# A change to a kernel

A Trainium2 kernel in Tile. Each change is traced through the code before it is run; then its result is given, and at the end why.

## The inputs

From the reference program:

~~~python
D_MODEL = 1024
BATCH = 1
SEQ = 1024
DEPTH = 1
CHUNK = 64
Q_BLOCK = 128
SB_HEADS = 8
SB_HEAD_DIM = 64
SB_WIDTH = SB_HEADS * SB_HEAD_DIM
HG_HEADS = 4
HG_HEAD_DIM = 128
HG_WIDTH = HG_HEADS * HG_HEAD_DIM
N_BRANCH = 2
D_FF = 4 * D_MODEL
IN_COLS = 3 * SB_WIDTH + 4 * HG_WIDTH + N_BRANCH * D_MODEL
EPS = 1e-6
kernel_name = "hybrid_stickbreak_hgrn2_gated_merge"
_drawn_inputs = setup_inputs
def setup_inputs(seed: int = 0) -> dict:
    key = jax.random.key(seed)
    ks = jax.random.split(key, 14)
    f32 = jnp.float32
    def nrm(k, shape, fan_in):
        return jax.random.normal(k, shape, f32) * (fan_in ** -0.5)
    return {
        "x": jax.random.normal(ks[0], (BATCH, SEQ, D_MODEL), f32),
        "norm1_g": 1.0 + 0.05 * jax.random.normal(ks[1], (DEPTH, D_MODEL), f32),
        "w_in": nrm(ks[2], (DEPTH, D_MODEL, IN_COLS), D_MODEL),
        "b_gate": 0.05 * jax.random.normal(ks[3], (DEPTH, N_BRANCH * D_MODEL), f32),
        "lb_logits": 0.5 * jax.random.normal(ks[4], (DEPTH + 1, HG_WIDTH), f32),
        "hg_norm_g": 1.0 + 0.05 * jax.random.normal(ks[5], (DEPTH, HG_WIDTH), f32),
        "w_o_sb": nrm(ks[6], (DEPTH, SB_WIDTH, D_MODEL), SB_WIDTH),
        "w_o_hg": nrm(ks[7], (DEPTH, HG_WIDTH, D_MODEL), HG_WIDTH),
        "w_out": nrm(ks[8], (DEPTH, D_MODEL, D_MODEL), D_MODEL),
        "norm2_g": 1.0 + 0.05 * jax.random.normal(ks[9], (DEPTH, D_MODEL), f32),
        "w_ff1": nrm(ks[10], (DEPTH, D_MODEL, D_FF), D_MODEL),
        "w_ff2": nrm(ks[11], (DEPTH, D_FF, D_MODEL), D_FF),
        "final_g": 1.0 + 0.05 * jax.random.normal(ks[12], (D_MODEL,), f32),
    }
def setup_inputs(seed=0):
    import zlib
    import numpy as np
    out = dict(_drawn_inputs(seed))
    spreads = {}
    factors = {'b_gate': 6.422, 'lb_logits': 2.921, 'hg_norm_g': 3.533}
    for name, (base, spread) in spreads.items():
        noise = np.random.default_rng([zlib.crc32(name.encode()), seed]).standard_normal(out[name].shape)
        drawn = base * np.exp(spread * noise) if base else spread * noise
        out[name] = __import__('jax').numpy.asarray(drawn.astype(out[name].dtype))
    for name, factor in factors.items():
        out[name] = (out[name] * factor).astype(out[name].dtype)
    return out
~~~

## The kernel

This version passes the check below. Parts that the changes do not touch are left out, as marked.

~~~python
from collections import deque
from contextlib import ExitStack
import concourse.bass as bass
import concourse.tile as tile
from concourse import mybir
from concourse._compat import with_exitstack
from concourse.masks import make_identity
F32 = mybir.dt.float32
F32R = mybir.dt.float32r
I32 = mybir.dt.int32
U8 = mybir.dt.uint8
AF = mybir.ActivationFunctionType
# ... lines 13 to 50 left out
):
# ... lines 52 to 75 left out
    def half(name, dt=F32):
# ... lines 77 to 84 left out
    lanes = {"main": Lane(), "fill": Lane()}
    cur = ["main"]
    def after(ins, earlier):
        if earlier is not None and earlier.ins is not ins.ins:
            tc.add_manual_dep(ins.ins, earlier.ins.name, NOSYNC, reason="issue order")
        return ins
# ... lines 91 to 99 left out
    def pe(ins):
        lane = lanes[cur[0]]
        for g in lane.gates:
            after(ins, g)
# ... lines 104 to 110 left out
    def load(dst, src):
        last_load[0] = after(nc.sync.dma_start(dst, src), last_load[0])
    last_lo, attended, silu = [None], [None], [None]
    turns = {"on": False, "act": None, "dve": None}
    def in_turn(engine, ins):
        if turns["on"]:
            after(ins, turns[engine])
# ... lines 118 to 120 left out
    def hi_copy(dst, src):
        hi_last[0] = after(in_turn("act", nc.scalar.copy(dst, src)), hi_behind[0])
    def lo_sub(dst, src, hi):
        return in_turn(
            "dve",
            nc.vector.tensor_tensor(out=dst, in0=src, in1=hi.bitcast(F32), op=ALU.subtract),
        )
    def hi_lo(h, l, src):
        hi_copy(h, src)
        return lo_sub(l, src, h)
# ... lines 131 to 176 left out
    def lower_bounds():
# ... lines 178 to 180 left out
        for j in range(2):
            nc.vector.tensor_tensor(
# ... lines 183 to 185 left out
                op=ALU.subtract,
# ... lines 187 to 220 left out
    def token_rstd(src, name, scr):
        ssq = small.tile([P, 1], F32, tag="ssq1", name=f"{name}_ss", bufs=4)
        in_turn(
            "act", after(nc.scalar.activation(scr, src, AF.Square, accum_out=ssq), last_evac[0])
        )
        return inv_rms(ssq, 1, 1.0 / D, name)
    class Acts:
        def __init__(self, name):
            self.name = name
            self.t = {}
        def make(self, half, kp):
            self.t[half, kp] = (
                slot(f"{self.name}h{half}{kp}", F32R),
                slot(f"{self.name}l{half}{kp}", F32R),
            )
            return self.t[half, kp]
        def mov(self, kt, half):
            h, l = self.t[half, kt // 2]
            c = (kt % 2) * 512
            return h[:, c : c + 512], l[:, c : c + 512]
        def stat(self, kt, tb):
# ... lines 242 to 248 stand in the diff
                banks[kt] = bank(f"xnt{half}{kt}_{b0}")[:, 0 : n * P]
            open_block("main")
            transpose(
                banks[kt][:, b * P : (b + 1) * P],
                xt[4 * half + b0 + b][:, kt * P : (kt + 1) * P],
            )
        ahead = 6 if between else 0
        for kt in range(ahead):
            turn_block(kt, 0)
        if between:
            between()
        for kt in range(KT):
            hi, lo = acts.t.get((half, kt // 2)) or acts.make(half, kt // 2)
            cs = slice(kt % 2 * 512 + b0 * P, kt % 2 * 512 + (b0 + n) * P)
# ... lines 263 to 268 stand in the diff
            in_turn(
                "dve",
                nc.vector.scalar_tensor_tensor(
                    out=lo[:, cs],
                    in0=pb,
                    scalar=g,
                    in1=hi[:, cs].bitcast(F32),
                    op0=ALU.mult,
                    op1=ALU.subtract,
                ),
            )
    class Quads:
        def __init__(self):
            self.raw, self.hl, self.s1 = {}, {}, []
        @staticmethod
        def part(t, pr, n):
            return t.rearrange("p (k t) -> p k t", k=2)[:, :, pr * P : (pr + n) * P]
        def fill(self, q, b0, src, name):
            for kp in range(KT // 2):
                if b0 == 0:
                    self.raw[q, kp] = slot(f"{name}q{q}{kp}")
                pb = bank(f"{name}t{q}{b0}{kp}")
                open_block("fill")
                for j in range(2):
                    for b in range(2):
                        kt, c = 2 * kp + j, 2 * j + b
                        transpose(
                            pb[:, c * P : (c + 1) * P],
                            src[4 * q + b0 + b][:, kt * P : (kt + 1) * P],
                        )
                last_evac[0] = after(
                    nc.scalar.copy(
                        self.part(self.raw[q, kp], b0, 2), pb.rearrange("p (k t) -> p k t", k=2)
                    ),
                    last_evac[0],
                )
                if q == 0:
                    self.split(1 + kp // 2, kp % 2, self.raw[q, kp], b0, 2)
        def split(self, i, kp, src, pr=0, n=4):
            if (i, kp) not in self.hl:
                self.hl[i, kp] = tuple(slot(f"sq{n_}{i}{kp}", F32R) for n_ in "hl")
            h, l = (self.part(t, pr, n) for t in self.hl[i, kp])
            self.last_lo = hi_lo(h, l, self.part(src, pr, n))
        def sums(self, pr, n, first=True, then=True):
            r = self.raw
            def tt(out, a, b, op):
                after(
                    nc.vector.tensor_tensor(
                        out=self.part(out, pr, n),
                        in0=self.part(a, pr, n),
                        in1=self.part(b, pr, n),
                        op=op,
                    ),
                    self.last_lo,
                )
            for kp in range(2):
                if pr == 0 and first:
                    self.s1.append(slot(f"sq1{kp}"))
                if first:
                    tt(self.s1[kp], r[1, kp], r[1, kp + 2], ALU.add)
                    tt(r[1, kp], r[0, kp], r[1, kp], ALU.subtract)
                    tt(r[0, kp], self.s1[kp], r[0, kp], ALU.subtract)
            for kp in range(2):
                if then:
                    tt(r[0, kp + 2], r[0, kp + 2], r[0, kp], ALU.subtract)
        def sum_form(self, i):
# ... lines 335 to 342 left out
            for kp in range(2):
                self.split(i, kp, src[kp])
# ... lines 345 to 348 left out
    class Unit:
        late = False
        roomy = ()
# ... lines 352 to 359 left out
        def load(self, upto=None):
            self.raw = self.raw or []
            for i, dmas in list(enumerate(self.pieces))[len(self.raw) : upto]:
                if i in self.roomy:
                    r = slot(f"{self.name}r{i}")
                else:
                    r = wpool.tile([P, 1024], F32, tag="raw", name=f"{self.name}r{i}")
                for lo_c, n, src in dmas:
                    kt = src.shape[1]
                    dst = r.rearrange("p (k c) -> p k c", k=kt)
                    load(dst[:, :, lo_c : lo_c + n], src)
                self.raw.append(r)
        def split(self, upto=None):
            self.load(upto)
            self.hl = self.hl or []
            for i, r in list(enumerate(self.raw))[len(self.hl) : upto]:
                if self.wide:
                    h = slot(f"{self.name}h{i}", F32R)
                    l = slot(f"{self.name}l{i}", F32R)
                else:
                    h = wpool.tile([P, 1024], F32R, tag="whi", name=f"{self.name}h{i}")
                    l = wpool.tile([P, 1024], F32R, tag="wlo", name=f"{self.name}l{i}")
                lo = after(after(hi_lo(h, l, r), last_lo[0]), attended[0])
                if self.name == "wf1":
                    after(lo, silu[0])
                self.hl.append((h, l))
# ... lines 386 to 391 left out
    class Stream:
        def __init__(self, eager=False):
            self.eager = eager
            self.jobs = []
            self.pos = 0
            self.gen = None
        def add(self, units, body):
            self.jobs.append((units, body))
            return len(self.jobs)
        def _start(self):
            units, body = self.jobs[self.pos]
            for u in units:
                u.split()
# ... lines 405 to 407 left out
        def prefetch(self):
            nxt = []
            for us, _ in self.jobs[self.pos + 1 :]:
# ... lines 411 to 413 left out
            if nxt:
                nxt[0].split()
# ... lines 416 to 418 left out
        def step(self):
            if self.gen is None:
                if self.pos >= len(self.jobs):
                    return False
                self._start()
            open_block("fill")
# ... lines 425 to 428 left out
        def advance(self, n, upto):
            for _ in range(n):
                if self.pos >= upto or not self.step():
                    return
        def finish(self, upto):
            while self.pos < upto:
                if not self.step():
                    return
    st, front = Stream(), Stream()
# ... lines 438 to 441 left out
    def proj_half(ps, hl, mov, nk, half, wcol=lambda k: k * P, ts=slice(0, 512)):
        wh, wl = hl
        for kt in range(nk):
            c = wcol(kt)
            xh, xl = (t[:, ts] for t in mov(kt, half))
            three(ps, wh[:, c : c + P], wl[:, c : c + P], xh, xl, kt == 0, kt == nk - 1)
            if kt % 2 == 1:
                yield
    def proj_jobs(group, acts):
        def body():
            for half in range(2):
                for name, unit, ep in group:
                    ps = bank(f"{name}_{half}")
                    yield from proj_half(ps, unit.hl[0], acts.mov, KT, half)
                    ep(ps, half)
        return st.add([u for _, u, _ in group], body)
    def token_steps(name, unit, acts, tbs, epilogue, lo_last=False):
        for tb in tbs:
            ps = bank(f"{name}_{tb}")[:, 0:256]
            for lo in (False, True) if lo_last else (None,):
                for kt in range(KT):
                    sh, sl = acts.stat(kt, tb)
                    wh, wl = unit.hl[kt // 4]
                    cs = slice((kt % 4) * 256, (kt % 4 + 1) * 256)
                    if lo is None:
                        three(ps, sh, sl, wh[:, cs], wl[:, cs], kt == 0, kt == KT - 1)
                        if kt == 3:
                            yield
                    elif lo:
                        matmul(ps, sh, wl[:, cs], start=False, stop=kt == KT - 1)
                    else:
                        matmul(ps, sh, wh[:, cs], start=kt == 0, stop=False)
                        matmul(ps, sl, wh[:, cs], start=False, stop=False)
                if lo is False:
                    yield
            epilogue(ps, tb)
            yield
# ... lines 479 to 495 left out
    xn = Acts("xn")
    def first_norms(tbs):
        (l, lc), (r, rc) = halves()
        means = {}
        for tb in tbs:
# ... lines 501 to 511 left out
        for tb in tbs:
# ... lines 513 to 521 left out
        for part in range(2):
            u_qk0.split(part)
    def norm1(tbs):
        for tb in tbs:
# ... lines 526 to 547 left out
    def v_split(h):
        r = vraw.pop(h)
        nc.vector.tensor_tensor(out=r[:, 0:512], in0=r[:, 512:], in1=r[:, 0:512], op=ALU.subtract)
        vt[h] = slot(f"V{h}", F32R)
        V = vt[h].rearrange("p (t s d) -> p t s d", s=2, d=DHS)
        hi_lo(V[:, :, 0, :], V[:, :, 1, :], r[:, 0:512].rearrange("p (t d) -> p t d", d=DHS))
    def v_stat(h, tb):
        return vt[h][:, tb * P : (tb + 1) * P]
    def qk_epilogue(h):
        def ep(ps, half):
# ... lines 558 to 564 left out
            last_lo[0] = lo_sub(QL[0:64, cs], ps[0:64], QH[0:64, cs])
# ... lines 566 to 571 left out
    class FirstUnit(Unit):
        def load(self, upto=None):
            if self.raw is None:
                r = wpool.tile([P, 1024], F32, tag="raw", name=f"{self.name}r0")
                dst = r.rearrange("p (k c) -> p k c", k=KT)
                for ks in (slice(0, 4), slice(4, 8)):
                    for c, n, src in self.pieces[0]:
                        load(dst[:, ks, c : c + n], src[:, ks])
                self.raw = [r]
                self.hl = [
                    tuple(
                        wpool.tile([P, 1024], F32R, tag=n, name=f"{self.name}{n}")
                        for n in ("whi", "wlo")
                    )
                ]
        def split(self, part=None):
            if part is None:
                return
            cs = slice(part * 512, (part + 1) * 512)
            (h, l), r = self.hl[0], self.raw[0]
            hi_lo(h[:, cs], l[:, cs], r[:, cs])
    class ValuePair:
        STAT = {1: (0, 0), 2: (0, 4), 4: (1, 4)}
        def __init__(self):
            self.raw, self.hl, self.form = {}, {}, {}
            self.X, self.p4, self.u2, self.u3, self.Y = {}, {}, {}, {}, {}
        def load(self, b, kp):
            i, j = int(b[0]) - 1, int(b[1]) - 1
            c0 = (C_V, C_I)[j]
            r = slot(f"vi{b}{kp}")
            r0 = i * 512 + kp * 256
            load(
                r.rearrange("p (k c) -> p k c", k=2),
# ... lines 605 to 619 stand in the diff
                if m < 3:
                    hl = tuple(slot(f"vi{n}{m}{kp}", F32R) for n in "hl")
                else:
                    hl = tuple(
                        wpool.tile([P, 1024], F32R, tag=t, name=f"vi{t}{m}{kp}")
                        for t in ("whi", "wlo")
                    )
                hi_lo(*hl, self.raw[self.WEIGHT[m], kp])
                self.hl[m, kp] = hl
        def stat(self, m, k, tb):
            if m in self.STAT:
                half_, k0 = self.STAT[m]
                return xn.stat(k0 + k, 4 * half_ + tb)
            c = (k % 2) * 512 + tb * P
            return tuple(t[:, c : c + P] for t in self.form[m, k // 2])
        def steps(self, m, banks, start):
            for k in range(4):
                wh, wl = (t[:, (k % 2) * 512 : (k % 2 + 1) * 512] for t in self.hl[m, k // 2])
                for tb, ps in banks.items():
                    three(ps, *self.stat(m, k, tb), wh, wl, start and k == 0, k == 3, True)
                    if len(banks) > 1 and tb % 2 == 1:
                        yield
                if len(banks) == 1 and k % 2 == 1:
                    yield
        def product(self, m, banks, start):
            open_block("fill")
            for _ in self.steps(m, banks, start):
                open_block("fill")
        def p1(self, tb):
            self.X[tb] = bank(f"viX{tb}")
            yield from self.steps(1, {tb: self.X[tb]}, True)
        def p2(self, tb):
            v = half(f"v1{tb}")
            nc.scalar.copy(v, self.X[tb])
            Z = bank(f"viZ{tb}")
            yield from self.steps(2, {tb: Z}, True)
            nc.vector.tensor_tensor(out=v, in0=v, in1=Z, op=ALU.add)
            self.store(vrows, 1, 0, tb, v)
        def store(self, rows_, first, half_, tb, v):
            r0 = first + half_ * 512 + tb * P
            nc.gpsimd.dma_start(rows_[r0 : r0 + P, :], v)
        def x4(self):
            banks = {tb: bank(f"viP{tb}") for tb in range(4)}
            self.product(4, banks, True)
            for tb in range(4):
                self.p4[tb] = half(f"vp4{tb}")
                nc.scalar.copy(self.p4[tb], banks[tb])
        def x6(self):
            self.product(6, self.X, False)
            for tb in range(4):
# ... lines 670 to 672 left out
                nc.scalar.copy(self.u2[tb], self.X[tb])
        def x7(self):
            self.product(7, self.X, False)
            for tb in range(4):
                self.u3[tb] = half(f"vu3{tb}")
                nc.scalar.copy(self.u3[tb], self.X[tb])
# ... lines 679 to 683 left out
            self.product(5, self.Y, True)
            for tb in range(4):
                v = self.u3[tb]
                nc.vector.tensor_tensor(out=v, in0=v, in1=self.Y[tb], op=ALU.add)
                self.store(irows, 0, 1, tb, v)
        def y3(self):
            self.product(3, self.Y, False)
            for tb in range(4):
                v = self.u2[tb]
                nc.vector.tensor_tensor(out=v, in0=v, in1=self.Y[tb], op=ALU.add)
                self.store(irows, 0, 0, tb, v)
    irows = dram("irows", [T, HGW])
    vi = ValuePair()
    def first_job():
        name, u_qk, ep = qk_item(0)
        u_qk.__class__ = FirstUnit
        def body():
            for half_, parts in enumerate((((0, 2), (2, 2)), ((0, 4),))):
                ps = bank(f"{name}_{half_}")
                for b0, n in parts:
                    ts = slice(b0 * P, (b0 + n) * P)
                    yield from proj_half(ps[:, ts], u_qk.hl[0], xn.mov, KT, half_, ts=ts)
# ... lines 706 to 714 stand in the diff
    def qk_job(h):
        j_qk[h] = proj_jobs([qk_item(h)], xn)
    for h in range(1, 5):
        qk_job(h)
    early = {}
    formd = {(m, kp): dram(f"form{m}{kp}", [P, 2, T]) for m in (3, 5, 6, 7) for kp in range(2)}
    def early_whole(half_, j):
# ... lines 722 to 728 stand in the diff
            hi_lo(*vi.form[m, kp], r)
            for i, t in enumerate(vi.form[m, kp]):
                nc.gpsimd.dma_start(formd[m, kp][:, i, :], t.bitcast(F32))
    def early_op(out, a, b, op):
        for kp in range(2):
            nc.vector.tensor_tensor(
                out=early[out + (kp,)],
                in0=early[a + (kp,)], in1=early[b + (kp,)], op=op,
            )
    def early_at(key):
        return (early[key + (kp,)] for kp in range(2))
    QB_ORDER = (7, 0, 6, 1, 5, 2, 4, 3)
    items = [(h, qb) for h in range(NHS) for qb in QB_ORDER]
    zs, wTt, seen = {}, {}, {}
    lastsel, turn_lo = [None], [None]
    def scores(h, qb):
        open_block("main")
        nk = (qb + 1) * P
        QH, QL, KS = qk[h]
        rm = slot_n(f"rm{h}_{qb}", nk)
        step = 320 if nk == 640 else 512
        for s0 in range(0, nk, step):
# ... lines 751 to 767 left out
    nc.gpsimd.affine_select(
        out=above, in_=above, pattern=[[1, P]], compare_op=ALU.is_ge, fill=0.0, base=0,
# ... lines 770 to 774 left out
    def weights(h, qb):
# ... lines 776 to 779 left out
        for i, (a, b) in enumerate(parts):
# ... lines 781 to 789 left out
            if i == 1 or (qb == 5 and h in (2,)):
                after(sc, turn_lo[0])
    def turn(h, qb, between):
# ... lines 793 to 812 left out
        for i, (th, tl) in order[::-1] if qb == NT - 1 else order:
# ... lines 814 to 816 left out
            if qb == NT - 1 and i == 0:
                between()
# ... lines 819 to 824 left out
            hi_last[0] = after(
# ... lines 826 to 831 left out
            turn_lo[0] = in_turn(
                "dve",
                nc.vector.scalar_tensor_tensor(
                    out=tl[:, 0:n, qs], in0=src, scalar=-1.0,
                    in1=th[:, 0:n, qs].bitcast(F32), op0=ALU.add, op1=ALU.subtract,
# ... lines 837 to 841 left out
    def values(h, qc):
# ... lines 843 to 860 left out
        nc.scalar.copy(tmp[r : r + DHS, :], po[other : other + DHS, :])
# ... lines 862 to 903 left out
    def hg_job(h, key):
# ... lines 905 to 909 left out
        j_hg[h] = proj_jobs([(f"pj{key}{h}", u, ep(h))], xn)
# ... lines 911 to 916 left out
    def make_masks():
# ... lines 918 to 937 left out
        nc.vector.tensor_tensor(out=m_odd, in0=m_gt, in1=m_odd, op=ALU.subtract)
# ... lines 939 to 943 left out
    def hg_levels(h):
# ... lines 945 to 956 left out
        def pairs_of(name, n, *products):
# ... lines 958 to 960 left out
            after(hi_lo(h_, l_, t), turn_lo[0] if "sd0" in name else None)
# ... lines 962 to 983 left out
        yield
        for l in range(7):
# ... lines 986 to 988 left out
            if l <= 2:
                sums = sums_of(pairs)
# ... lines 991 to 1014 left out
            for half_, cs in halves():
# ... lines 1016 to 1020 left out
            if l == 0:
                for i, cs in halves():
                    mul(chunks(sc[:, cs]), chunks(sums[i]), over_chunks(ident))
            elif l == 1:
                lay(masks[0], sums[0], 1)
            elif l == 2:
                for m, S in zip(masks[-2:], sums):
# ... lines 1028 to 1030 left out
            elif l < 5:
                for half_, cs in halves():
                    nc.vector.copy_predicated(
                        chunks(sc[:, cs]), over_chunks(masks[l - 1]), chunks(banks[half_])
                    )
            else:
                for i, b in enumerate(blocks):
                    src = S[0:H].rearrange("p (c b t) -> p c b t", c=NT, t=H)[:, :, i, :]
                    nc.scalar.copy(chunks(sc)[b : b + H, :, b + H : b + 2 * H], src)
            yield
    def hg_tail(h):
# ... lines 1042 to 1046 left out
        for half in range(2):
# ... lines 1048 to 1052 left out
            nc.scalar.copy(ktk[:, half * 512 : half * 512 + n * P], pk[:, : n * P])
        yield
        open_block("main")
        for half in range(2):
# ... lines 1057 to 1076 left out
        yield
        ons = []
        for half in range(2):
# ... lines 1080 to 1095 left out
            yield
        for half, cs in halves():
# ... lines 1098 to 1110 left out
            yield
        ohg[h] = g
    class Split:
# ... lines 1114 to 1116 left out
        def put(self, i, src, behind=None):
            h, l = slot(f"{self.name}h{i}", F32R), slot(f"{self.name}l{i}", F32R)
            after(hi_lo(h, l, src), behind)
            self.t[i] = (h, l)
        def mov(self, kt, half):
            h, l = self.t[kt]
# ... lines 1123 to 1128 left out
    def sub(out, a, b):
        return nc.vector.tensor_tensor(out=out, in0=a, in1=b, op=ALU.subtract)
# ... lines 1131 to 1138 left out
    def out_weight_sums():
        b11, b12, b21, b22 = (out_block(i, j) for i in range(2) for j in range(2))
        plain = ((1, b11), (3, b12), (2, b22), (4, b21))
        summed = ((1, b12), (3, b22), (2, tw[1]), (4, tw[2]))
        for op, ways in ((ALU.bypass, plain), (ALU.add, summed)):
            for i, src in ways:
                for r in range(4):
                    rs = slice(r * P, (r + 1) * P)
                    after(nc.gpsimd.dma_start(tw[i][rs], src[rs], accum_op=op), lastsel[0])
                    yield
    def gate_bias(which, cb):
        return prm[:, BG + which * KT + cb : BG + which * KT + cb + 1]
    def gate_cols(which, cb):
        c0 = (C_GA, C_GB)[which] + cb * P
        return slice(c0, c0 + P)
    class RawUnit(Unit):
        late = True
        def __init__(self, cb):
            dmas = [
                [(0, P, W_IN[:, gate_cols(w, cb)].rearrange("(k p) c -> p k c", p=P))]
                for w in range(2)
            ]
            super().__init__(f"wga{cb}", dmas)
        def split(self):
            if self.hl is not None:
                return
            self.load()
            ra, rb = self.raw
# ... lines 1167 to 1174 stand in the diff
            if len(self.hl) == 1:
                t = slot(f"{self.name}t", F32R)
# ... lines 1177 to 1182 stand in the diff
            wh, wl = u.hl[wt]
            for k in range(4):
                c = (w0 + k) * P
                xh, xl = xn.mov(k0 + k, half_)
                three(
                    ps, wh[:, c : c + P], wl[:, c : c + P], xh, xl, start and k == 0, k == 3, True
                )
                if k % 2 == 1:
                    yield
        def body():
            p1, p14, g1 = (half(f"{n}_{cb}") for n in ("p1", "p14", "g1"))
            ps, p4 = bank(f"pga{cb}"), bank(f"pgq{cb}")
            if cb >= 6:
                load_g1(cb - 6)
            yield from steps_of(ps, 0, 0, 0, 0, True)
            hi_behind[0] = nc.scalar.copy(p1, ps)
            nc.scalar.dma_start(pd[cb][:, 0, :], p1)
            if cb == 0:
                u.split_t()
            st.prefetch()
            hi_behind[0] = None
            yield from steps_of(p4, 1, 0, 1, 4, True)
            add(p14, p1, p4)
            nc.gpsimd.dma_start(pd[cb][:, 1, :], p14)
            yield from steps_of(ps, 0, 4, 0, 4, False)
# ... lines 1208 to 1211 left out
        return st.add([u], body)
# ... lines 1213 to 1217 left out
    def sum_forms():
        yield from range(7)
        for i, m in enumerate((6, 5, 7, 3)):
            for kp in range(2):
# ... lines 1222 to 1224 left out
                yield
# ... lines 1226 to 1228 left out
        yield from range(8)
        gp[0].split()
    def sb_job(cp):
        src = W_OSB[:, cp * 256 : (cp + 1) * 256].rearrange("(k p) c -> p k c", p=P)
        unit = Unit(f"wo0{cp}", [[(0, 256, src)]])
        def body():
            if cp == 0:
                side.append(sum_forms())
            for j in range(2):
# ... lines 1238 to 1241 left out
                for i, cs in halves():
# ... lines 1243 to 1245 left out
                    ):
                        next(side[0], None)
                        yield
# ... lines 1249 to 1251 left out
                    else:
                        y = half(f"ys{cb}")
                        nc.scalar.copy(y, ps)
                        nc.scalar.dma_start(yd[cb][:, i, :], y)
        return st.add([unit], body)
# ... lines 1257 to 1271 left out
    class GatePair:
        def __init__(self, cb):
            self.cb = cb
        def load(self):
            cb = self.cb
            self.raw = [
                wpool.tile([P, 1024], F32, tag="raw", name=f"wg{cb}r{i}") for i in range(2)
            ]
            for i, s_, which in ((0, 0, 0), (0, 1, 1), (1, 1, 1)):
                load(
                    self.raw[i][:, s_ * 512 : (s_ + 1) * 512].rearrange("p (k c) -> p k c", k=4),
                    W_IN[i * 512 : (i + 1) * 512, gate_cols(which, cb)].rearrange(
                        "(k p) c -> p k c", p=P
                    ),
                )
            self.wo = half(f"wor{cb}")
            load(
                self.wo.rearrange("p (k c) -> p k c", k=4),
                W_OHG[:, cb * P : (cb + 1) * P].rearrange("(k p) c -> p k c", p=P),
            )
# ... lines 1292 to 1296 left out
        def split(self, behind=None):
            cb = self.cb
            r0, r1 = self.raw
            s0, s1 = slice(0, 512), slice(512, 1024)
            sub(r0[:, s0], r0[:, s1], r0[:, s0])
            sub(r1[:, s0], r1[:, s1], r0[:, s0])
            h, l = (
                wpool.tile([P, 1024], F32R, tag=t, name=f"{t}g{cb}") for t in ("whi", "wlo")
            )
            after(hi_lo(h, l, r1), behind)
            self.w = {6: (h[:, s0], l[:, s0]), 3: (h[:, s1], l[:, s1])}
            sub(r0[:, s1], r1[:, s1], r0[:, s1])
            h, l = (slot(f"tg{n}{cb}", F32R) for n in "hl")
            after(hi_lo(h, l, r0), behind)
            self.w.update({5: (h[:, s0], l[:, s0]), 7: (h[:, s1], l[:, s1])})
            h, l = (half(f"wo{n}{cb}", F32R) for n in "hl")
            hi_lo(h, l, self.wo)
            self.hg = h, l
        def product(self, i, ps, start):
            open_block("fill")
# ... lines 1317 to 1322 left out
        def hg_product(self, i):
            open_block("fill")
# ... lines 1325 to 1338 left out
        def x7(self):
            self.product(7, self.X, False)
            p1, p14 = self.p[:, 0:512], self.p[:, 512:1024]
            add(p1, p1, self.Y)
            add(p1, p1, self.X)
            add(p14, p14, self.X)
            self.gate(p1, 1)
            self.gate(p14, 0)
        def late_half(self):
            ps = self.hg_product(1)
            p1, p14, y = self.p[:, 0:512], self.p[:, 512:1024], self.y[:, 512:1024]
            mul(y, y, p14)
            mul(p1, p1, ps)
            add(y, y, p1)
# ... lines 1353 to 1363 left out
        def out(self, i, y):
            kp, j = self.cb // 2, self.cb % 2
            if i == 0:
                if (0, kp) not in mgs.t:
                    mgs.make(0, kp)
                hi_lo(*(t[:, j * 512 : (j + 1) * 512] for t in mgs.t[0, kp]), y)
# ... lines 1370 to 1375 left out
            if i == 1:
                s1 = half(f"fs1{self.cb}")
                sub(s1, a21, a22)
                put("a", a22)
                sub(a21, a11, a21)
                put("3", a21)
                sub(a11, s1, a11)
# ... lines 1383 to 1389 left out
    def gates():
        for v, n, m in zip(gates_in, gates_in[1:] + [None], gates_in[2:] + [None] * 2):
# ... lines 1392 to 1394 left out
            if n:
                n.split(v.u2_sum)
# ... lines 1397 to 1399 left out
            else:
                out_form["11"].split(1)
                last_lo[0] = v.u2_sum
                out_form["11"].split()
# ... lines 1404 to 1411 left out
    def norm2_token(tb):
# ... lines 1413 to 1415 left out
        sums = []
        for i, cs in enumerate(cuts):
            ssq = small.tile([P, 1], F32, tag="ssq1", name=f"n2_{tb}_ss{i}", bufs=4)
            after(
# ... lines 1420 to 1424 left out
            sums.append(ssq)
        r = inv_rms(sums, 1, 1.0 / D, f"n2_{tb}")
        yield
# ... lines 1428 to 1435 left out
        after(nc.gpsimd.dma_start(hd[tb], hres[tb]), last_power[0])
# ... lines 1437 to 1441 left out
    def out_ask(n, roomy=()):
        if n not in out_form:
            src = tw[int(n)] if len(n) == 1 else out_block(int(n[0]) - 1, int(n[1]) - 1)
            out_form[n] = out_unit(n, src)
            out_form[n].roomy = roomy
            out_form[n].load()
    def out_operands(w=(), m=(), behind=False):
        for n in w:
            out_ask(n)
            out_form[n].split()
        for n in m:
# ... lines 1453 to 1460 left out
            def split(n=n, raw=raw):
                for (h, l), r in zip(merged[n], raw):
                    hi_lo(h, l, r)
            if behind:
                return split
            split()
    def out_product(ps, a, w, tb, start):
        open_block("fill")
# ... lines 1469 to 1479 left out
    def out_start():
        merged["11"] = [mgs.t[0, kp] for kp in range(2)]
        merged["12"] = [mgs.t[0, kp] for kp in range(2, 4)]
        for tb in range(NT):
            hres.append(slot(f"h{tb}"))
        for tb in range(4):
# ... lines 1486 to 1489 left out
            for ins in (
                nc.scalar.activation(hres[tb][:, right], oW[tb], AF.Identity, scale=-1.0),
                nc.scalar.copy(hres[tb][:, left], oW[tb]),
# ... lines 1493 to 1506 left out
        for tb in range(4):
# ... lines 1508 to 1515 left out
        for tb in range(4):
# ... lines 1517 to 1519 left out
            turn_dve(sub(h, h, oX[tb]))
            nc.gpsimd.dma_start(hres[tb], X[rows(tb), :], accum_op=ALU.add)
# ... lines 1522 to 1526 left out
        for tb in range(4):
            out_product(oX[tb], "3", "3", tb, False)
            h = hres[tb][:, right]
            turn_dve(sub(h, h, oX[tb]))
# ... lines 1531 to 1536 left out
        for tb in range(4):
            u = pairs[tb % 2]
            (u.split if tb < 2 else u.sums)()
# ... lines 1540 to 1542 left out
            nc.gpsimd.dma_start(hres[4 + tb], X[rows(4 + tb), :], accum_op=ALU.add)
# ... lines 1544 to 1560 left out
    class UpPair:
        def __init__(self, j):
            self.j = j
        def load(self):
            self.raw = []
            for i in range(2):
                if self.j < 3:
                    r = slot(f"w1_{self.j}r{i}")
                else:
                    r = wpool.tile([P, 1024], F32, tag="raw", name=f"w1_{self.j}r{i}")
                r = r.rearrange("p (k c) -> p k c", k=4)
                src = W_F1[i * 512 : (i + 1) * 512, self.j * 256 : (self.j + 1) * 256]
                load(r, src.rearrange("(k p) c -> p k c", p=P))
                self.raw.append(r)
        def split(self):
            self.split_b11()
            self.split_b2()
        def split_b11(self):
            j = self.j
            r0 = self.raw[0]
            if j == 3:
                c_ = slot(f"b11{j}", F32R).rearrange("p (n k c) -> p n k c", n=2, k=4)
                c_h, c_l = c_[:, 0], c_[:, 1]
            else:
                c_h, c_l = (
                    half(f"b11{n}{j}", F32R).rearrange("p (k c) -> p k c", k=4) for n in "hl"
                )
            hi_lo(c_h, c_l, r0[:, :, 0:P])
            self.w = {1: (c_h, c_l)}
        def split_b2(self):
# ... lines 1591 to 1599 left out
            lo = hi_lo(d_h, d_l, r1)
# ... lines 1601 to 1603 left out
        def sums(self):
            r0, r1 = self.raw
            b11, b12, b21, b22 = (r[:, :, c : c + P] for r in (r0, r1) for c in (0, P))
            sub(b11, b12, b11)
            sub(b12, b22, b12)
            sub(b22, b22, b11)
            sub(b21, b21, b22)
        def sum_hi(self, i):
# ... lines 1612 to 1617 left out
            return nc.scalar.copy(h, self.raw[i])
# ... lines 1619 to 1624 left out
        def product(self, i, ps, start, stop=False, c0=0, n=512, ks=range(4)):
            open_block("fill")
# ... lines 1627 to 1635 left out
        def w1(self, c0=0, n=512):
            if c0 == 0:
                self.W = bank(f"pW{self.j}")
                self.p1 = half(f"p1_{self.j}")
            self.product(1, self.W, c0 == 0, False, c0, n)
            if c0 + n == 512:
                last_evac[0] = nc.scalar.copy(self.p1, self.W)
# ... lines 1643 to 1648 left out
        def x6(self):
# ... lines 1650 to 1652 left out
            add(self.u2, self.p1, self.X)
# ... lines 1654 to 1656 left out
        def x7(self):
            self.product(7, self.X, False)
            self.a22 = half(f"a22_{self.j}")
            add(self.a22, self.p1, self.X)
# ... lines 1661 to 1663 left out
        def x4(self):
            self.product(4, self.X, False, True)
            add(self.p1, self.p1, self.X)
            self.s12 = slot(f"s12_{self.j}")
            add(self.s12[:, 0:512], self.a11, self.a22)
            relu_square(self.p1, self.p1)
        def x4_end(self):
            add(self.s12[:, 512:1024], self.p1, self.a22)
            self.put(1, self.s12, 2)
            sub(self.p1, self.p1, self.a11)
            self.put(6, self.p1)
# ... lines 1675 to 1678 left out
        def y3_end(self):
# ... lines 1680 to 1682 left out
            sub(self.u2, self.u2, self.a22)
            self.put(7, self.u2)
    pairs = [UpPair(j) for j in range(NPAIR)]
    def prepare(j):
        if j < NPAIR:
            u = pairs[j]
            u.load()
            u.split()
            u.sums()
# ... lines 1692 to 1760 left out
    def finish_tokens(tb, earlier=None, scaled=False):
# ... lines 1762 to 1771 left out
        ):
            if tb % 2 == 1 and n == 0 or scaled:
                nc.scalar.mul(y[:, cs], hres[tb][:, cs], r)
            else:
                after(
# ... lines 1777 to 1791 left out
    def down_load(i):
# ... lines 1793 to 1795 left out
        s_, raw = {}, {}
        for m, b0, b1, _ in GROUPS[gi]:
            for q in (b0, b1):
# ... lines 1799 to 1801 left out
                    t = wpool.tile([P, 1024], F32, tag="raw", name=f"w2_{i}{q}")
# ... lines 1803 to 1813 left out
    def down_split(i):
# ... lines 1815 to 1817 left out
        s_, raw = din.pop(i)
        ops[i] = []
        for n_, (m, b0, b1, sign) in enumerate(GROUPS[gi]):
            tag = f"{m}_{c}"
            src = raw[b0]
            if b1 is not None:
                src = raw["12" if m == 3 else b1]
                (add if sign > 0 else sub)(src, raw[b0], raw[b1])
# ... lines 1826 to 1833 left out
            after(hi_lo(th, tl, src), behind)
            sh, sl = (two_rows(slot(f"s{n}{tag}", F32R)) for n in "hl")
            after(hi_lo(sh, sl, s_[m]), behind)
            ops[i].append((m, sh, sl, th, tl))
    def down_products(c, tb, m, sh, sl, th, tl, c0=0, n=512, first=0, last=NCH - 1):
        open_block("fill")
# ... lines 1840 to 1847 left out
    def land(m, tb, part=slice(0, 512)):
        for q, sign in LANDS[m]:
# ... lines 1850 to 1852 left out
            ins = (add if sign > 0 else sub)(h[:, cs], h[:, cs], pmb[m, tb][:, part])
# ... lines 1854 to 1888 left out
                for tb in (0, 1) if i == 0 else (i + 1,):
                    hres[tb] = slot(f"hb{tb}")
                    load(hres[tb], hd[in_half(tb)])
            if gi == 1 and c == 0:
                gfb[0] = slot("gf")
                load(gfb[0], final_g.partition_broadcast(P))
            if last and c < 4:
                half_ssq(2 * c, 0)
                half_ssq(2 * c, 1)
                finish_tokens(2 * c)
                half_ssq(2 * c + 1, 0)
                mul(hres[2 * c + 1][:, 0:512], hres[2 * c + 1][:, 0:512], gfb[0][:, 0:512])
    for tb in (0, 1):
        load_x(tb)
    load_vectors(0, 1)
    u_qk0.load()
    vi.load("11", 0)
    load_x(2)
    vi.load("11", 1)
    load_x(3)
    vi.load("21", 0)
    load_x(4)
# ... lines 1911 to 1916 stand in the diff
    open_block("main")
    keep_warm(3)
    norm_transpose(xn, 0, 0, 2, lambda: keep_warm(2))
    front.advance(4, 1)
    vi.split(1)
    norm1((2, 3))
    front.advance(4, 1)
    norm_transpose(xn, 0, 2, 2)
# ... lines 1925 to 1965 stand in the diff
    v_split(0)
    scores(*items[1])
    st.jobs[1][0][0].split()
    vi.y3()
    n_fill = 9 * 6 + 2 * 7 + 2 * 9
    n_first = 0
    ready = deque()
    wsums = out_weight_sums()
    done = 0
    for i, it in enumerate(items):
        if i + 1 < len(items):
            weights(*items[i + 1])
        if i + 2 < len(items):
            st.finish(j_qk[items[min(i + 4, len(items) - 1)][0]])
            scores(*items[i + 2])
        if i % 2 == 1:
            next(wsums, None)
        ahead = it[0] + 1
        if ahead < NHS and i % NHS in (2, 5):
            (v_load if i % NHS == 2 else v_split)(ahead)
        want = n_first + (i + 1) * (n_fill - n_first) // len(items)
        st.advance(want - done, j_first_hg)
        done = want
        before = ready.popleft() if ready else None
        def between():
            if before:
                values(*before)
        r = turn(*it, between)
        if i == len(items) - 2:
            attended[0] = turn_lo[0]
        if it[1] != NT - 1:
            between()
# ... lines 1998 to 2002 left out
    st.finish(j_first_hg)
    FILL = (4.5, 3.0, 2.6, 2.65, 3.6)
    owed, tails = 0.0, 0
    for h in range(NHG + 1):
# ... lines 2007 to 2012 left out
        while going:
            going = False
            for g in (lev, tail):
                if next(g, StopIteration) is not StopIteration:
                    going = True
                    owed += FILL[h]
                    st.advance(int(owed), upto)
                    owed -= int(owed)
                    if h == NHG:
                        tails += 1
                        if tails == 4:
                            st.finish(j_sb[3])
# ... lines 2025 to 2027 left out
        if h + 1 < NHG:
            st.finish(j_hg[h + 1])
# ... lines 2030 to 2032 left out
    st.finish(j_sb[3])
# ... lines 2034 to 2047 left out
    for tb in range(NT):
# ... lines 2049 to 2052 left out
        if tb in (4, 6):
            turns["on"] = tb == 4
            hn.fill(0, tb - 4, hsrc, "hn")
# ... lines 2056 to 2059 left out
    hn.fill(1, 0, hsrc, "hn")
# ... lines 2061 to 2063 left out
    hn.sums(0, 2, then=False)
    hn.fill(1, 2, hsrc, "hn")
# ... lines 2066 to 2068 left out
    for u in first:
        last_evac[0] = after(u.sum_hi(1), last_evac[0])
    hn.sums(2, 2, then=False)
    first[0].sum_lo(1)
    hn.sum_form(6)
    after(first[1].sum_lo(1), hn.last_lo)
# ... lines 2075 to 2080 left out
    after(first[1].sum_lo(0), hn.last_lo)
# ... lines 2082 to 2086 left out
    hn.sums(0, 4, first=False)
    hn.sum_form(4)
    hn.sum_form(3)
    after(pairs[2].split_b2(), hn.last_lo)
    pairs[2].sums()
# ... lines 2092 to 2098 left out
def kernel(**inputs):
# ... lines 2100 to 2102 left out
    from concourse import mybir as _mybir
    from concourse.bass_utils import run_bass_kernel_spmd as _run
# ... lines 2105 to 2122 left out
~~~

## The check

Each version is built for the chip and then run in the instruction-level simulator with its race detector on. The run must end, and the outputs must be finite and agree with the reference within bounds. A version can fail by a data race, a semaphore race, a deadlock, NaN or inf, wrong values, a read of memory that it has not written, or a refusal by the build. The simulator fills memory that was never written with NaN and refuses most reads of bytes that still belong to an earlier tile. Tile gives a tile its slot at its first write; tiles of one tag take their slots in the order in which the code first writes them, while other ready work may be reordered; a deadlock over slots is found when the kernel is built.

## Change 1, to the kernel above

~~~diff
--- before.py
+++ after.py
@@ -242,7 +242,7 @@
             h, l = self.t[tb // 4, kt // 2]
             c = (kt % 2) * 512 + (tb % 4) * P
             return h[:, c : c + P], l[:, c : c + P]
-    def norm_transpose(acts, half, b0, n, between=None):
+    def norm_transpose(acts, half, b0, n, between=None, fill=None):
         banks = {}
         def turn_block(kt, b):
             if kt not in banks:
@@ -263,6 +263,8 @@
             for b in range(n):
                 if b > 0 or kt >= ahead:
                     turn_block(kt, b)
+            if fill:
+                fill()
             pb = banks[kt]
             g = prm[:, G1 + kt : G1 + kt + 1]
             in_turn("act", nc.scalar.activation(hi[:, cs], pb, AF.Identity, scale=g))
@@ -605,15 +607,12 @@
                 W_IN[r0 : r0 + 256, c0 : c0 + 512].rearrange("(k p) c -> p k c", p=P),
             )
             self.raw[b, kp] = r
-        def sums(self):
-            def sub_(out, x, y):
-                nc.vector.tensor_tensor(out=out, in0=x, in1=y, op=ALU.subtract)
+        def minus(self, out, x, y):
             for kp in range(2):
-                b11, b12, b21, b22 = (self.raw[b, kp] for b in ("11", "12", "21", "22"))
-                sub_(b11, b12, b11)
-                sub_(b12, b22, b12)
-                sub_(b22, b22, b11)
-                sub_(b21, b21, b22)
+                nc.vector.tensor_tensor(
+                    out=self.raw[out, kp], in0=self.raw[x, kp], in1=self.raw[y, kp],
+                    op=ALU.subtract,
+                )
         WEIGHT = {1: "11", 2: "21", 3: "22", 4: "21", 5: "11", 6: "22", 7: "12"}
         def split(self, m):
             for kp in range(2):
@@ -706,9 +705,11 @@
                     if b0 + n == 4:
                         ep(ps, half_)
                     if half_ == 0:
-                        for p in (vi.p1, vi.p2):
-                            for tb in range(b0, b0 + n):
-                                yield from p(tb)
+                        for tb in range(b0, b0 + n):
+                            yield from vi.p1(tb)
+                if half_ == 0:
+                    for tb in range(4):
+                        yield from vi.p2(tb)
         return front.add([u_qk], body), u_qk
     j_first, u_qk0 = first_job()
     j_qk = {0: 0}
@@ -722,7 +723,8 @@
         for kp in range(2):
             h, l = (t.bitcast(F32) for t in xn.t[half_, 2 * j + kp])
             early[half_, j, kp] = t = slot(f"xw{half_}{j}{kp}")
-            nc.vector.tensor_tensor(out=t, in0=h, in1=l, op=ALU.add)
+            nc.scalar.copy(t, h)
+            nc.gpsimd.dma_start(t, l, accum_op=ALU.add)
     def early_form(m, *src):
         for kp, r in enumerate(src):
             vi.form[m, kp] = tuple(slot(f"ef{n}{m}{kp}", F32R) for n in "hl")
@@ -1167,8 +1169,7 @@
             h, l = (
                 wpool.tile([P, 1024], F32R, tag=t, name=f"{self.name}{t}") for t in ("whi", "wlo")
             )
-            hi_lo(h, l, ra)
-            sub(rb, ra, rb)
+            after(sub(rb, ra, rb), after(hi_lo(h, l, ra), last_lo[0]))
             sub(rb[:, 512:], rb[:, 512:], rb[:, 0:512])
             self.hl = [(h, l)]
         def split_t(self):
@@ -1177,6 +1178,8 @@
                 self.hl.append((t[:, 0:512], t[:, 512:]))
                 hi_lo(*self.hl[1], self.raw[1][:, 512:])
     raw_units = [RawUnit(cb) for cb in range(KT)]
+    for u in raw_units[:2]:
+        u.roomy = (1,)
     def raw_job(cb):
         u = raw_units[cb]
         def steps_of(ps, wt, w0, half_, k0, start):
@@ -1911,6 +1914,7 @@
     vi.load("21", 1)
     for tb in range(5, NT):
         load_x(tb)
+    st.jobs[0][0][0].load()
     load_vectors(1, 6)
     turns["on"] = True
     first_norms((0, 1))
@@ -1925,41 +1929,43 @@
     vi.split(2)
     norm1(range(4, NT))
     front.advance(12, 1)
-    norm_transpose(xn, 1, 0, 4)
+    st.jobs[0][0][0].split()
+    norm_transpose(xn, 1, 0, 4, None, lambda: front.advance(1, 1))
     turns["on"] = False
     for kp in range(2):
         for b in ("12", "22"):
             vi.load(b, kp)
-    st.jobs[0][0][0].load()
     turn_vectors(1, 6)
     lower_bounds()
     first_row()
-    front.advance(4, 1)
-    vi.sums()
-    front.finish(j_first)
+    vi.minus("11", "12", "11")
     for half_, j in ((1, 0), (1, 1), (0, 0)):
         early_whole(half_, j)
+    front.finish(j_first)
+    vi.minus("12", "22", "12")
+    vi.minus("22", "22", "11")
+    vi.minus("21", "21", "22")
+    vi.split(4)
+    st.finish(j_qk[1])
     early_op((1, 1), (1, 0), (1, 1), ALU.add)
-    st.finish(j_qk[1])
-    vi.split(4)
+    early_op((1, 0), (0, 0), (1, 0), ALU.subtract)
     vi.x4()
-    early_op((1, 0), (0, 0), (1, 0), ALU.subtract)
     early_op((0, 0), (1, 1), (0, 0), ALU.subtract)
     early_form(6, *early_at((0, 0)))
     vi.split(6)
+    early_form(7, *early_at((1, 0)))
     vi.x6()
-    early_form(7, *early_at((1, 0)))
     early_whole(0, 1)
+    vi.split(7)
     early_op((0, 1), (0, 1), (0, 0), ALU.subtract)
-    vi.split(7)
+    early_form(5, *early_at((1, 1)))
     vi.x7()
-    early_form(5, *early_at((1, 1)))
     vi.split(5)
     v_load(0)
     for kp in range(2):
         vi.load("22", kp)
+    early_form(3, *early_at((0, 1)))
     vi.y5()
-    early_form(3, *early_at((0, 1)))
     vi.split(3)
     scores(*items[0])
     weights(*items[0])
~~~

### Trace

1. Hunks in the diff's order.
- `norm_transpose` gains `fill`, called once per `kt` after the transposes and before the evacuation of that `kt`.
- `ValuePair.sums` becomes `minus(out, x, y)` on `raw`.
- `first_job` runs all `p2` steps after both parts and all `p1` steps (banks `viX*`, `viZ*`).
- `early_whole` becomes a ScalarE copy plus a GpSimd accumulating DMA into `xw*`.
- `RawUnit.split` gains issue-order edges; `roomy = (1,)` is set for two units.
- `st.jobs[0]`'s load and split (tags `raw`, `whi`, `wlo`) move earlier.
- The main sequence passes `lambda: front.advance(1, 1)` as `fill` and reorders the differences, splits and forms.

2. `minus`: do the values survive? The old order was b11=b12-b11, b12=b22-b12, b22=b22-b11, b21=b21-b22. The four new calls give the same chain. Raw "11" is overwritten before `front.finish`, but its only earlier reader is `vi.split(1)`, which is coded long before. `split(2)` reads "21" before `vi.minus("21", "21", "22")`. `split(4)`, `split(6)`, `split(7)` and `split(5)` all come after their differences. Closed.

3. New body of `first_job`, counted in yields. `proj_half` yields after kt 1, 3, 5 and 7, so 4 per call. `steps` with one bank yields at k=1 and k=3, so 2 per `p1` or `p2`.
- Yields 1-4: part (0,2), token blocks 0 and 1.
- Yields 5-8: `p1(0)`, `p1(1)`.
- Yields 9-12: part (2,2).
- Yields 13-16: `p1(2)`, `p1(3)`.
- Yields 17-24: `p2(0)` to `p2(3)`.
- Yields 25-28: half 1, kt pairs (0,1), (2,3), (4,5), (6,7).

4. Calls ahead of the second half. `front.advance(4, 1)` reaches yield 4, after `norm_transpose(xn, 0, 0, 2, ...)`. The next `advance(4, 1)` reaches yield 8, after `vi.split(1)`. Then come `norm_transpose(xn, 0, 2, 2)`, `vi.split(2)` and `front.advance(12, 1)`, which reaches yield 20: part (2,2), `p1(2)`, `p1(3)`, `p2(0)`, `p2(1)`. Half 0 is complete for these, and `split(2)` precedes the first `p2`. Closed. The old code also stood at 20 here, and its later `advance(4, 1)`, now removed, ended exactly at 24.

5. `norm_transpose(xn, 1, 0, 4, None, lambda: front.advance(1, 1))`. `between` is None, so `ahead` is 0 and the loop runs kt 0 to 7, calling `fill` eight times. That reaches yields 21 to 28. Does any of these read half 1 before it is written?
- kt=0 to 3: yields 21-24, `p2(2)` and `p2(3)`, half 0 only. Safe.
- kt=4: yield 25 finishes `p2(3)`, takes the half 1 bank and multiplies kt 0, 1. Both were evacuated in iterations 0 and 1. Safe.
- kt=5: yield 26, kt 2, 3. Safe.
- kt=6: yield 27, kt 4, 5, evacuated in iterations 4 and 5. Safe.
- kt=7: yield 28, kt 6, 7. Iteration 6 wrote kt 6. The evacuation of kt 7 stands after `fill()` in this same iteration.

6. The last trip with addresses. At kt=7, `acts.t.get((half, kt // 2))` returns the pair (1,3) made at kt=6. Iteration 6 wrote columns 0:512, since cs = 0..512. In iteration 7, `fill()` runs `three(ps, ..., xh, xl, ...)` for kt=7 with `mov(7, 1)`: c = (7 % 2) * 512 = 512, so columns 512:1024 of `xnh13` and `xnl13`. Their writers, `nc.scalar.activation(hi[:, cs], pb, AF.Identity, scale=g)` and the `scalar_tensor_tensor` into `lo[:, cs]`, are issued only afterwards.

7. Could dependency tracking repair this? Tile derives dependencies in the order in which the code issues accesses, so the matmul is the earlier access and the activation becomes a write after a read, waiting for the matmul. No earlier write of those columns through this tile exists in the printed code. The tile has its slot from the write at kt=6, and the other half of that slot is unwritten or holds an earlier tile's bytes. Both cases are refused.

8. Could the count be off by one? Lines 405-407 and 425-428 are left out. The old totals (20, then 4 to finish the value products, then `finish`) agree with one yield per step, and KT is 8. A hidden extra advance would only move the read earlier. The finding holds.

9. `early_whole`: `nc.gpsimd.dma_start(t, l, accum_op=ALU.add)` has fp32 views on both sides in SBUF. By the Trainium skill's DMA page, accumulation during DMA is allowed from GpSimd only, and it is issued there. The page warns that other accesses to the destination must wait. Here the copy before and the `early_op` after touch the same tile `t`, so Tile orders them. Closed.

10. `p1`/`p2` banks: four `viX` banks stay open as before, and each `p2` reads X before x6 accumulates onto it. `first_mm` on `viZ` lands in its own bank. Closed.

11. `whi`/`wlo`: job 0's split comes earlier and `split(4)` now precedes `st.finish(j_qk[1])`. Job 0's weights are split before `split(4)` claims slots, so its matmuls need none of the later tiles. The slot counts are left out, and nothing printed closes a cycle.

12. `RawUnit`: the edges go from `sub` to `lo_sub` and from `lo_sub` to an earlier `last_lo`, both on VectorE. `roomy` only moves piece 1 to a `slot`; that space total cannot be formed from the printed lines.

13. Weighing: step 6 is certain on every schedule, because the order in the code fixes the read before the write. The forecast is a read of unwritten or foreign bytes in `xnh13`/`xnl13`, ahead of any NaN reaching an output.

Verdict before the run: it reads memory that it has not written, or goes out of bounds (chance of passing: 5 in 100).

### Result

The version read memory that it had not written, or went out of bounds.

~~~text
RuntimeError: Attempt to read data for sbuf tensor xnh13_622 (id: 92) accessed memory that's potentially conflicting with
  - n1scr3_321 (line 66, id: 58)
~~~

## Trying a fix

Step 6 of the trace found this: `xnh13` is the half 1, pair 3 high tile, and `n1scr3` is the earlier tile whose bytes still lie there. A repair must issue the evacuation before `fill()`. No other call passes `fill`.

~~~diff
--- before.py
+++ after.py
@@ -264,6 +264,4 @@
                 if b > 0 or kt >= ahead:
                     turn_block(kt, b)
-            if fill:
-                fill()
             pb = banks[kt]
             g = prm[:, G1 + kt : G1 + kt + 1]
@@ -280,4 +278,6 @@
                 ),
             )
+            if fill:
+                fill()
     class Quads:
         def __init__(self):
~~~

With `fill()` behind both writers, call 28 reads kt 6 and 7 only after their evacuation. The TensorE order stays the same: transposes of a `kt`, the fill, then the next transposes. The transpose bank's readers now come before any value bank is taken, so no new bank cycle appears. The remaining risk is a fault that the first one hid, such as slot space for `xw`, the forms or the `roomy` pieces, whose totals rest on unprinted lines. Chance of passing: 77 in 100.

The patched version passed the check.

The run confirms that order, on the simulator; the patched version was not run on a chip. It cures the fault and keeps all eight fill calls, but none now precedes its own evacuation, which only the eighth needed. "A repair must issue the evacuation before `fill()`" is too strong: leaving step 28 to `front.finish(j_first)` also would. "before any value bank is taken" is false: the `viX` banks, `viZ0` and `viZ1` are taken by step 20.

## Why change 1 failed

The rule, from the code and the message, is that a read must stand after its write in code order, since Tile cannot make it wait for a write issued later. Before the change, `front` stopped at step 24 and half 1 was left to `front.finish(j_first)`, behind all evacuations. A chip would be harmed: the later write is held behind the matmul, which multiplies stale bytes.

The trace in hindsight. Steps 3 to 6 decided it, and the recount agrees with them.

Step 7 left open whether the bytes are unwritten or an earlier tile's. The message shows the earlier-tile case.

Step 8 bridged lines left out of `Stream.step`; the message and the patched version's pass agree with one yield per step. Steps 11 and 12 rested on slot counts and space that are not printed. The patched version keeps the moved splits, the accumulating DMA and `roomy`, so their doubts close as far as the check goes, those over slots and space in its build.

To carry over. When a loop drives another job's generator as filler, add up the yields already taken and map each trip to what that step reads. Compare this with what the loop has written before the filler call, the last trip above all.
